# A change to a kernel

A Trainium2 kernel in raw Bass. Each change is traced through the code before it is run; then its result is given, and at the end why.

## The inputs

From the reference program:

~~~python
D_MODEL = 1024
BATCH = 1
SEQ = 256
DEPTH = 2
NORM_EPS = 1e-6
GLA_HEADS = 4
GLA_DV = D_MODEL // 8
GLA_DK = GLA_DV // 2
GLA_LOWRANK = 16
GLA_TAU = 16.0
GLA_CHUNK = 64
NSA_HEADS = 8
NSA_KV_GROUPS = 2
NSA_HEAD_DIM = D_MODEL // 16
CMP_BLOCK = 32
CMP_STRIDE = 16
CMP_HIDDEN = 4 * NSA_HEAD_DIM
SEL_BLOCK = 64
N_SELECT = 8
WINDOW = 512
Q_BLOCK = 128
D_INNER = 2 * D_MODEL
SSM_HEAD_DIM = 64
SSM_HEADS = D_INNER // SSM_HEAD_DIM
SSM_GROUPS = 4
SSM_STATE = 128
CONV_K = 4
SSM_CHUNK = 64
CONV_CH = D_INNER + 2 * SSM_GROUPS * SSM_STATE
FFN_DENSE = ((8 * D_MODEL // 3 + 127) // 128) * 128
N_EXPERTS = 8
TOP_K = 2
FFN_EXPERT = 7 * D_MODEL // 2
N_EVEN = (DEPTH + 1) // 2
N_ODD = DEPTH // 2
HYB_SPLITS = (GLA_HEADS * GLA_DK, GLA_HEADS * GLA_DK, GLA_HEADS * GLA_DV, GLA_LOWRANK, GLA_HEADS * GLA_DV,
              NSA_HEADS * NSA_HEAD_DIM, 6 * NSA_KV_GROUPS * NSA_HEAD_DIM, 3 * NSA_HEADS)
HYB_IN = sum(HYB_SPLITS)
SSM_SPLITS = (D_INNER, CONV_CH, SSM_HEADS)
def setup_inputs(seed=0):
    out = dict(first_inputs(seed))
    for name, value in second_inputs(seed + 1).items():
        if name != "x":
            out[name + "_2"] = value
    return out
def setup_inputs(seed=0):
    import zlib
    import numpy as np
    out = dict(_drawn_inputs(seed))
    spreads = {}
    factors = {'gla_gk_bias': 5.297,
     'nsa_cmp_pe': 4.675,
     'ssm_conv_b': 4.262,
     'ssm_d': 2.986,
     'pre_norm_gain_2': 2.835,
     'post_norm_gain_2': 3.711,
     'b_ada_2': 2.973}
    for name, (base, spread) in spreads.items():
        noise = np.random.default_rng([zlib.crc32(name.encode()), seed]).standard_normal(out[name].shape)
        drawn = base * np.exp(spread * noise) if base else spread * noise
        out[name] = __import__('jax').numpy.asarray(drawn.astype(out[name].dtype))
    for name, factor in factors.items():
        out[name] = (out[name] * factor).astype(out[name].dtype)
    return out
~~~

## The kernel

This version passes the check below. Parts that the changes do not touch are left out, as marked.

~~~python
import math
from collections import namedtuple
from contextlib import ExitStack, nullcontext
import numpy as np
import concourse.bass as bass
from concourse import mybir
F32 = mybir.dt.float32
F32R = mybir.dt.float32r
I32 = mybir.dt.int32
U32 = mybir.dt.uint32
ALU = mybir.AluOpType
ACT = mybir.ActivationFunctionType
AX = mybir.AxisListType
D = 1024
T = 256
NT = 2
KD = 8
EPS = 1e-6
NEG = -1e30
SLOT = 4096
RING = 6
HALF = 2048
QUARTER = 1024
# ... lines 24 to 28 left out
NI = EXPERT_TILES // 2
# ... lines 30 to 39 left out
    at, out = 0, {}
    for name, width in widths:
# ... lines 42 to 48 left out
    at, out = 0, {}
    for name, width in widths:
# ... lines 51 to 60 left out
    def tick(self, sem, name, by=1):
        n = self.reached.get(sem.name, 0) + by
        self.reached[sem.name] = n
        self.brought[name] = (sem, n)
        return sem, by
    def when(self, name):
        return (None, 1) if self.known is None else self.known[name]
# ... lines 68 to 77 left out
class Banks:
# ... lines 79 to 97 left out
        held, self.turn = self.turn[-n:], self.turn[:-n]
        return held
# ... lines 100 to 106 stand in the diff
    "row_spread", "row_copied", "mix_turned", "mix_rounded", "mix_split", "added",
    "proj_out_a", "proj_out_v", "proj_turned",
# ... lines 109 to 117 left out
    "over_landed0", "over_landed1", "over_turned", "over_tensor", "over_vector", "over_scalar",
# ... lines 119 to 122 left out
    def __init__(self, arena, at=0):
        self.arena, self.at = arena, at
# ... lines 125 to 137 left out
        self.S = Semaphores(*(ctx.enter_context(nc.semaphore(n)) for n in SEMAPHORES))
        self.ledger = Ledger()
        self.tick, self.when = self.ledger.tick, self.ledger.when
        CL, CW = const_layout()
        PL, PW = param_layout()
        def sb(name, shape, dt=F32):
            return ctx.enter_context(nc.sbuf_tensor(name, shape, dt))
        self.cst = sb("cst", [128, CW])
        self.par = sb("par", [128, PW])
        self.small = sb("small", [128, 800])
        self.X = sb("X", [128, NT, D])
# ... lines 149 to 156 left out
        self.macc = sb("macc", [128, 3 * D])
        self.mods = sb("mods", [128, 6, 24])
        self.st = sb("st", [128, 64])
# ... lines 160 to 166 left out
        self.C = {n: self.cst[:, a:a + w] for n, (a, w) in CL.items()}
# ... lines 168 to 179 left out
        self.E = MoeSpace(self)
        self.N = SecondSpace(self)
        self.norm_space = NormSpace(self.arena)
        A = Space(self.arena, self.norm_space.end + 2048)
        self.final_space = [A.get(D), A.get(4, 512)]
        self.stream = Stream(self)
# ... lines 186 to 193 left out
        self.squares = 0
# ... lines 195 to 197 left out
        self.xn = A.get(NT, D)
# ... lines 199 to 239 left out
        A.at = mark
# ... lines 241 to 258 left out
        self.sp, self.sp2 = A.get(NT, 32), A.get(NT, 32)
# ... lines 260 to 276 left out
        self.xn = A.get(NT, D)
        self.hx = k.arena[:, A.at:A.at + KD * T].rearrange("p (k n) -> p k n", k=KD)
        A.at = NormSpace(k.arena).end
# ... lines 280 to 284 left out
        after = A.at
# ... lines 286 to 293 left out
        A.at = after
        self.own = [A.get(HALF) for _ in range(2)]
# ... lines 296 to 313 left out
class Stream:
    def __init__(self, k):
        d = k.d
        self.halves, self.first, self.chunks, self.chunk_of = [], {}, [], {}
        self.back = []
        for i in range(6):
# ... lines 320 to 322 left out
            self.back += steps[0:3] + before + steps[3:] + late + [("sum", i, 0)] + [g for g in gates if g not in late]
        self.back += [("rest", 5, 0), ("rest", 5, 1), ("gates", 5, 0)]
        self.at = {}
# ... lines 326 to 334 stand in the diff
            if u + 1 < len(us):
                for j in range(us[u + 1][0] // 2, us[u + 1][0] // 2 + us[u + 1][1] // 2):
                    self.add_slots("dense_gu", d["dense_gu"], j, 1)
# ... lines 338 to 344 stand in the diff
        for q in range(N_EXP * NI + 2):
            if q < N_EXP * NI:
                self.add_slots("moe_gu", d["moe_gu"], q, 1)
# ... lines 348 to 367 stand in the diff
            self.chunks.append((src, width, freed))
def landed(k, key):
    c = k.stream.chunk_of[key]
    return k.landed[c % RING], 16 * (c // RING + 1), k.ring[c % RING]
# ... lines 372 to 382 stand in the diff
        if c == k.stream.chunk_of["half", k.stream.first["second0"]] + SPLITS + RING:
            over_sync(sp, k)
        if c >= RING:
            sp.wait_ge(*k.when(k.stream.chunks[c - RING][2]))
        sp.dma_start(k.ring[c % RING][:, 0:width], src).then_inc(k.landed[c % RING], 16)
    for t in range(NT):
        for c in range(2):
            sp.wait_ge(*k.when(f"s1.added{2 * t + c}"))
            sp.dma_start(k.out[t * 128:(t + 1) * 128, c * 512:(c + 1) * 512], k.X[:, t, c * 512:(c + 1) * 512]).then_inc(S.out_landed, 16)
    sp.wait_ge(S.out_landed, 64)
def split_scalar(a, k, upto):
    while k.at_half["scalar"] <= min(upto, len(k.stream.halves) - 1):
# ... lines 395 to 401 left out
        a.activation(k.high[m % SPLITS][:, 0:w], raw[:, 0:w], ACT.Copy).then_inc(k.S.half_rounded, 1)
def split_vector(v, k, upto):
    while k.at_half["vector"] <= min(upto, len(k.stream.halves) - 1):
        m = k.at_half["vector"]
        k.at_half["vector"] += 1
        src, w = k.stream.halves[m]
# ... lines 408 to 419 left out
def mm(pe, out, a, b, start=True, stop=True):
    return pe.matmul(out, a, b, start=start, stop=stop, skip_group_check=True)
# ... lines 422 to 429 left out
BACK_PAUSE = ("gate", 4, 2 * KD)
def back_vector(v, k):
# ... lines 432 to 436 left out
        return
# ... lines 438 to 444 stand in the diff
        m = k.macc[:, part * D:(part + 1) * D]
        v.wait_ge(sem, value)
        if n == 0:
            v.wait_ge(*when("c.silu" if i == 0 else f"mod{i - 1}.sum" if kind == "step" else f"mod{i - 1}.gates"))
            v.tensor_scalar(m, w[:, :], c, None, ALU.mult).then_inc(*tick(S.mod_stepped, f"mod{i}.step{r}"))
        else:
            v.wait_ge(*when(f"mod{i}.step{before}"))
            v.scalar_tensor_tensor(out=m, in0=w[:, :], scalar=c, in1=m, op0=ALU.mult, op1=ALU.add).then_inc(*tick(S.mod_stepped, f"mod{i}.step{r}"))
    elif kind == "sum":
        bank = k.banks[k.bank_of.get(f"mod{i}.sum", 0)]
        m = k.mods[:, i, 8:16]
        v.wait_ge(*when(f"mod{i}.sum"))
        v.tensor_tensor(k.mods[:, i, 0:16], bank[:, 0:16], bias[:, 0:16], ALU.add).then_inc(*tick(S.mod_ready, f"mod{i}.summed"))
        v.wait_ge(*when(f"mod{i}.summed"))
        v.scalar_tensor_tensor(out=m, in0=m, scalar=1.0, in1=k.V[f"n{i}"], op0=ALU.add, op1=ALU.mult).then_inc(*tick(S.mod_ready, f"mod{i}.ready"))
    else:
        bank = k.banks[k.bank_of.get(f"mod{i}.gates", 0)]
        m = k.mods[:, i, 16:24]
        v.wait_ge(*when(f"mod{i}.gates"))
        v.tensor_tensor(m, bank[:, 16:24], bias[:, 16:24], ALU.add).then_inc(*tick(S.mod_ready, f"mod{i}.{'gated' if i < 4 else 'biased'}"))
        if i >= 4:
            v.wait_ge(*when(f"mod{i}.biased"))
            v.tensor_tensor(m, m, k.V[f"post{i - 4}"], ALU.mult).then_inc(*tick(S.mod_ready, f"mod{i}.gated"))
def back_tensor(pe, k):
# ... lines 469 to 472 left out
    if kind in ("step", "gate", "rest"):
        return
    lo, hi, steps = (0, 16, f"mod{i}.step15") if kind == "sum" else (16, 24, f"mod{i}.step23")
# ... lines 476 to 488 stand in the diff
        step(e, k)
def newton_vector(v, k, name, y, v2, t0):
    S, tick, when = k.S, k.tick, k.when
    v.wait_ge(*when(f"{name}.root"))
    v.reciprocal(y, t0).then_inc(*tick(S.vector_step, f"{name}.b"))
    v.wait_ge(*when(f"{name}.b"))
    v.tensor_tensor(t0, y, v2, ALU.mult).then_inc(*tick(S.vector_step, f"{name}.c"))
    v.wait_ge(*when(f"{name}.c"))
    v.tensor_tensor(t0, t0, y, ALU.mult).then_inc(*tick(S.vector_step, f"{name}.d"))
    v.wait_ge(*when(f"{name}.d"))
    v.tensor_scalar(t0, t0, -0.5, 1.5, ALU.mult, ALU.add).then_inc(*tick(S.vector_step, f"{name}.e"))
    v.wait_ge(*when(f"{name}.e"))
    v.tensor_tensor(y, y, t0, ALU.mult).then_inc(*tick(S.vector_step, f"{name}.y"))
    v.wait_ge(*when(f"{name}.y"))
def root_scalar(a, k, name, t0, v2):
    a.wait_ge(*k.when(f"{name}.mean"))
    a.activation(t0, v2, ACT.Sqrt).then_inc(*k.tick(k.S.norm_rooted, f"{name}.root"))
def fill(pe, k, banks, n):
    bank = banks.borrow(pe, "fill")
# ... lines 508 to 510 left out
def norm_tensor(pe, k, i, banks):
# ... lines 512 to 522 left out
    if i == 0:
        pe.wait_ge(*k.when("mod0.step10"))
        fill(pe, k, k.banks_turn, 5)
        back_until(pe, k, "tensor", 0, "sum")
# ... lines 527 to 533 stand in the diff
        rows = slice(t * 128, (t + 1) * 128)
        bank = k.banks[k.bank_of.get(f"n{i}.{t}.0", 0)]
        a.wait_ge(*when(f"n{i}.turn{t}.0"))
        for j in range(4):
            a.activation(fulls[2 * t][:, j, :], bank[:, j * 128:(j + 1) * 128], ACT.Identity, bias=k.mods[:, i, j:j + 1],
                         scale=k.mods[:, i, 8 + j:9 + j]).then_inc(*tick(S.norm_filled_a, f"n{i}.full{t}.0"))
# ... lines 540 to 553 stand in the diff
        v.wait_ge(*when(f"n{i}.{t}.a"))
# ... lines 555 to 562 stand in the diff
        bank = k.banks[k.bank_of.get(f"n{i}.{t}.1", 0)]
        v.wait_ge(*when(f"n{i}.turn{t}.1"))
# ... lines 565 to 572 left out
def square(a, k, name, t, c, into):
    a.activation(into, k.X[:, t, c * 512:(c + 1) * 512], ACT.Square,
                 accum_out=k.st[:, 56 + 2 * t + c:57 + 2 * t + c]).then_inc(*k.tick(k.S.squared, f"{name}.squared{2 * t + c}"))
# ... lines 576 to 579 left out
        bank = k.banks_turn.take(pe, f"{name}.{c}", f"{name}.copied{c}")
# ... lines 581 to 586 left out
        bank = k.banks[k.bank_of.get(f"{name}.{c}", 0)]
# ... lines 588 to 593 left out
        bank = banks.take(pe, f"{name}.gate.{c}", f"{name}.gate.copied{c}")
# ... lines 595 to 656 left out
def hybrid_tensor(pe, k):
    S, when = k.S, k.when
# ... lines 659 to 665 left out
    for name, width in HYB_ITEMS:
        m = k.stream.at["hyb", name]
        outs = {}
        for q in range(4):
            w = [x.rearrange("p (k n) -> p k n", k=2) for x in half(pe, k, m + q)]
            for n in range(4 if name in FEATURES else 2):
# ... lines 672 to 674 left out
                for kk in range(2):
# ... lines 676 to 679 left out
                    else:
                        last = mm3(pe, outs[n][:, 0:width], [x[:, c, n * 128:(n + 1) * 128] for x in (k.hH, k.hL)], [x[:, kk, :] for x in w],
                                   c == 0, c == 7)
            last.then_inc(S.half_used, 1)
# ... lines 684 to 692 stand in the diff
    while live:
        advance(live)
        back_steps(pe, k, "tensor", 2, ("gates", 1, 0))
    k.back_banks = one
    pe.wait_ge(*when("hyb.low2"))
# ... lines 698 to 706 left out
    pe.wait_ge(*when("hyb.low6"))
    out_tail(pe, k, "hyb", [(m + c, k.rT, c) for c in range(4, 8)])
def item_freed(name, n):
    return (f"rest.vs{n}",) if name == "rest" else (f"{name}.moved{n}",)
# ... lines 711 to 717 stand in the diff
        for q in range(4):
# ... lines 719 to 722 left out
            advance(live)
# ... lines 724 to 729 stand in the diff
    while live:
        advance(live)
    a.activation(k.dtw3[:, :, 0:32], k.dtw[:, :, :], ACT.Copy).then_inc(*k.tick(k.S.small_split, "dtw.high"))
    a.activation(k.row3[:, :, 0:8], k.router, ACT.Copy).then_inc(*k.tick(k.S.small_split, "row3.high"))
    split_scalar(a, k, k.stream.first["hyb_out"] + 3 + SPLITS)
    squares_scalar(a, k, "hyb", k.stream.first["hyb_out"] + 8)
def item_scalar(a, k, name, banks):
    S, tick, Y = k.S, k.tick, k.Y
    if name == "kv":
        for g in range(2):
            a.activation(Y.vc2[0:64, g, :], banks[1][64 * g:64 * g + 64, 0:256], ACT.Copy).then_inc(*tick(S.proj_out_a, "kv.moved1"))
            a.activation(Y.vc2[64:128, g, 0:255], banks[1][64 * g:64 * g + 64, 1:256], ACT.Copy).then_inc(*tick(S.proj_out_a, "kv.moved1"))
        a.activation(Y.keys[:, 1, :], banks[1][:, 256:512], ACT.Copy).then_inc(*tick(S.proj_out_a, "kv.moved1"))
    elif name == "qb":
        a.activation(Y.qb[:, 2:4, :], banks[1][:, :].rearrange("p (a n) -> p a n", a=2), ACT.Copy, scale=0.125).then_inc(*tick(S.proj_out_a, "qb.moved1"))
    elif name == "rest":
        for t in range(NT):
            a.activation(Y.lr[:, t, :], banks[t][:, 256:272], ACT.Copy).then_inc(*tick(S.proj_out_a, f"rest.lr{t}"))
            a.activation(Y.gb[:, t, :], banks[t][:, 272:296], ACT.Exp, scale=-1.0).then_inc(*tick(S.proj_out_a, f"rest.exp{t}"))
    elif name == "qk":
        a.activation(Y.ka, banks[1][:, :].rearrange("p (a n) -> p a n", a=2), ACT.Copy).then_inc(*tick(S.proj_out_a, "qk.moved1"))
    elif name == "va":
        a.activation(Y.va[:, 1, :], banks[1][:, :], ACT.Copy).then_inc(*tick(S.proj_out_a, "va.moved1"))
# ... lines 753 to 755 left out
def hybrid_vector(v, k):
# ... lines 757 to 763 stand in the diff
        for q in range(4):
# ... lines 765 to 769 left out
            back_steps(v, k, "vector", HYB_BACK[name])
# ... lines 771 to 776 stand in the diff
    while live:
        advance(live)
        back_steps(v, k, "vector", 2, ("gates", 1, 0))
    v.wait_ge(*k.when("dtw.high"))
    v.tensor_tensor(k.dtw3[:, :, 32:64], k.dtw[:, :, :], k.dtw3[:, :, 0:32], ALU.subtract).then_inc(*k.tick(k.S.vector_step, "dtw.low"))
    v.wait_ge(*k.when("row3.high"))
    v.tensor_tensor(k.row3[:, :, 8:16], k.router, k.row3[:, :, 0:8], ALU.subtract).then_inc(*k.tick(k.S.vector_step, "row3.low"))
# ... lines 784 to 788 left out
    S, tick, when, Y = k.S, k.tick, k.when, k.Y
# ... lines 790 to 809 left out
        bank = banks.take(pe, f"{name}.mix{c}", f"{name}.low{c}")
# ... lines 811 to 819 left out
        bank = k.banks[k.bank_of.get(f"{name}.mix{c}", 0)]
# ... lines 821 to 825 left out
        bank = k.banks[k.bank_of.get(f"{name}.mix{c}", 0)]
# ... lines 827 to 834 left out
    S, tick, when, Y = k.S, k.tick, k.when, k.Y
    bank = banks.take(pe, "gla.lr", "gla.lrT")
    for t in range(NT):
        pe.wait_ge(*when(f"rest.lr{t}"))
        last = turn(pe, k, bank[0:16, t * 128:(t + 1) * 128], Y.lr[:, t, :])
    last.then_inc(*tick(S.gla_tensor, "gla.lr"))
    yield
    bank = banks.take(pe, "gla.z", "gla.z")
    pe.wait_ge(*when("gla.lrT"))
    for j in range(2):
        last = mm(pe, bank[:, j * 256:(j + 1) * 256], k.gkup[:, j * 128:(j + 1) * 128], Y.lrT[0:16, :])
# ... lines 846 to 848 left out
    bank = banks.take(pe, "gla.ke", "gla.kem")
# ... lines 850 to 857 left out
        bank = banks.take(pe, f"gla.att{t}", f"gla.bounded{t}")
# ... lines 859 to 871 left out
        bank = banks.take(pe, f"gla.state{t}", f"gla.kept{t + 1}")
# ... lines 873 to 882 left out
        bank = banks.take(pe, f"gla.out{t}", f"gla.squared{4 * t + 3}")
# ... lines 884 to 900 left out
    yield from mix_tensor(pe, k, "hyb", Y.mix, (0, 2), after, ("gla.done0", "gla.done1"))
def gla_scalar(a, k):
    S, tick, when, Y = k.S, k.tick, k.when, k.Y
# ... lines 904 to 906 left out
    a.activation(lf, lf, ACT.Exp, scale=-1.0).then_inc(*tick(S.gla_scalar, "gla.exp"))
# ... lines 908 to 912 left out
    for n in range(4):
        s = slice(64 * n, 64 * n + 64)
        for j in range(2):
            a.activation(Y.ke[:, j, s], Y.z[:, j, s], ACT.Exp, bias=Y.z[:, j, 64 * n + 63:64 * n + 64],
                         scale=-1.0).then_inc(*tick(S.gla_scalar, "gla.toend"))
    a.activation(Y.eb, Y.z, ACT.Exp).then_inc(*tick(S.gla_scalar, "gla.eb"))
    a.activation(lf, zf, ACT.Exp, scale=-1.0).then_inc(*tick(S.gla_scalar, "gla.down"))
# ... lines 920 to 927 left out
        bank = k.banks[k.bank_of.get(f"gla.out{t}", 0)]
# ... lines 929 to 940 left out
def gla_vector(v, k):
    S, tick, when, Y = k.S, k.tick, k.when, k.Y
# ... lines 943 to 947 left out
    bank = k.banks[k.bank_of.get("gla.z", 0)]
# ... lines 949 to 975 left out
        bank = k.banks[k.bank_of.get(f"gla.att{t}", 0)]
# ... lines 977 to 985 left out
    for t in range(NT):
        bank = k.banks[k.bank_of.get(f"gla.state{t}", 0)]
        v.wait_ge(*when(f"gla.stated{t}"))
        for n in (2 * t, 2 * t + 1)[0:2 - t]:
            src = bank[:, 256 * (n % 2):256 * (n % 2) + 256].rearrange("p (a b) -> p a b", a=2)
# ... lines 991 to 1021 left out
    S, tick, when, Y = k.S, k.tick, k.when, k.Y
# ... lines 1023 to 1027 left out
            sem, value, w = landed(k, ("cmp", j, q))
# ... lines 1029 to 1034 left out
    bank = banks.take(pe, "cmp.hid", "cmp.hid")
    for c in range(4):
        last = turn(pe, k, bank[:, 32 * c:32 * c + 30], Y.flat_h[0:30, 128 * c:128 * c + 128], 30)
# ... lines 1038 to 1040 left out
    bank = banks.take(pe, "cmp.kv", "cmp.kcT", "cmp.vcm")
# ... lines 1042 to 1046 left out
        last = mm(pe, bank[0:120, 64:128], Y.four[:, h, :], k.cmp2[:, 1, h, :], h == 0, h == 1)
    last.then_inc(*tick(S.cmp_tensor, "cmp.valued"))
    yield
    bank = banks.take(pe, "cmp.s", "cmp.biased")
# ... lines 1051 to 1062 left out
    bank = banks.take(pe, "cmp.p", "cmp.moved")
    pe.wait_ge(*when("cmp.kept"))
    for t in range(NT):
        last = turn(pe, k, bank[0:120, t * 128:(t + 1) * 128], Y.pc[:, t, :])
# ... lines 1067 to 1070 left out
        bank = banks.take(pe, f"cmp.o{t}", f"cmp.done{t}")
# ... lines 1072 to 1076 left out
    yield from gate_tensor(pe, k, "hyb", 0, banks)
def compressed_scalar(a, k):
    S, tick, when, Y = k.S, k.tick, k.when, k.Y
    yield from idle(8)
    a.wait_ge(*when("cmp.used1.3"))
    a.activation(Y.flat_h[0:30, :], k.banks[k.bank_of.get("cmp.flat", 0)][0:30, :], ACT.Copy).then_inc(*tick(S.cmp_scalar, "cmp.flat"))
# ... lines 1083 to 1085 left out
    a.activation(Y.htm, Y.htm, ACT.Exp, scale=-2.0 * math.sqrt(2.0 / math.pi)).then_inc(*tick(S.cmp_scalar, "cmp.exp"))
# ... lines 1087 to 1093 left out
    a.activation(Y.pcT[0:120, :, :], k.banks[k.bank_of.get("cmp.p", 0)][0:120, 0:256].rearrange("p (a b) -> p a b", a=2),
                 ACT.Copy).then_inc(*tick(S.cmp_scalar, "cmp.moved"))
    yield
    yield from idle(3)
    yield from gate_scalar(a, k, "hyb", Y.gate)
def compressed_vector(v, k):
    S, tick, when, Y = k.S, k.tick, k.when, k.Y
# ... lines 1101 to 1107 stand in the diff
                v.wait_ge(*when("cmp.used0.3"))
            else:
                v.wait_ge(*when("kv.moved1"))
                v.wait_ge(*when("kv.moved0"))
            for g in range(2):
                for q in range(2):
                    v.tensor_tensor(Y.win[:, 8 * q:8 * q + 8, 15 * g:15 * g + 15], windows(Y.kc2 if j == 0 else Y.vc2, g, q),
                                    pe_[:, j, 8 * q:8 * q + 8].unsqueeze(2).broadcast_to([128, 8, 15]), ALU.add).then_inc(*tick(S.cmp_vector, f"cmp.win{j}"))
        if n < 9:
            yield
    bank = k.banks[k.bank_of.get("cmp.hid", 0)]
# ... lines 1119 to 1139 left out
    bank = k.banks[k.bank_of.get("cmp.kv", 0)]
# ... lines 1141 to 1184 left out
    S, tick, when = k.S, k.tick, k.when
# ... lines 1186 to 1217 left out
def attend_scalar(a, k, name, A, branches, pairs, before=None):
    S, tick, when = k.S, k.tick, k.when
# ... lines 1220 to 1241 left out
def attend_vector(v, k, name, A, branches, pairs, table, slope, finish, before=None):
    S, tick, when = k.S, k.tick, k.when
# ... lines 1244 to 1276 left out
    Y, when = k.Y, k.when
# ... lines 1278 to 1287 left out
    yield from mix_tensor(pe, k, "hyb", Y.mix, (4, 6), banks, ("nsa.done1.0", "nsa.done1.1"))
# ... lines 1289 to 1292 left out
    S, tick, when, Y = k.S, k.tick, k.when, k.Y
# ... lines 1294 to 1308 left out
def dense_tensor(pe, k):
    S, tick, when = k.S, k.tick, k.when
# ... lines 1311 to 1318 left out
    for u in range(-1, len(us)):
        if u + 1 < len(us):
            for it in range(us[u + 1][1] // 2):
                j = us[u + 1][0] // 2 + it
                outs = [turns.take(pe, f"up{j}.{q}", f"up{j}.gated{q}") for q in range(2)]
                for part in range(4):
                    hi, lo = (x.rearrange("p (k n) -> p k n", k=2) for x in half(pe, k, k.stream.at["dense_gu", j] + part))
                    for q in range(2):
                        for r in range(2):
                            c = 256 * r + 128 * q
                            for kk in range(2):
                                n = 2 * part + kk
# ... lines 1331 to 1337 stand in the diff
                fill(pe, k, turns, 2)
            pe.wait_ge(*when(f"act{f + nt - 1}.low"))
            for kk in range(nt):
                m = k.stream.at["dense_down", f // 2 + kk // 2] + kk % 2
# ... lines 1342 to 1353 left out
def up_scalar(a, k, j):
    S, tick, when = k.S, k.tick, k.when
    a.wait_ge(S.half_used, k.stream.at["dense_gu", j] + 4)
    for q in range(2):
        n = 2 * j + q
        bank = k.banks[k.bank_of.get(f"up{j}.{q}", 0)]
# ... lines 1360 to 1370 left out
    S, tick, when = k.S, k.tick, k.when
    for q in range(2):
        n = 2 * j + q
        bank = k.banks[k.bank_of.get(f"up{j}.{q}", 0)]
# ... lines 1375 to 1407 left out
def dense_vector(v, k):
# ... lines 1409 to 1412 left out
    for u in range(-1, len(us)):
        if u + 1 < len(us):
            for it in range(us[u + 1][1] // 2):
                j = us[u + 1][0] // 2 + it
                for part in range(4):
                    split_vector(v, k, k.stream.at["dense_gu", j] + part + SPLITS)
# ... lines 1419 to 1425 stand in the diff
                if f + kk >= DENSE_TILES - 4:
                    break
                split_vector(v, k, k.stream.at["dense_down", f // 2 + kk // 2] + kk % 2 + SPLITS)
# ... lines 1429 to 1436 left out
def mamba_tensor(pe, k):
    S, tick, when, M = k.S, k.tick, k.when, k.M
    halves, beside = k.banks_turn.only(0, 1, 2, 3), k.banks_turn.only(4, 5, 6, 7)
# ... lines 1440 to 1487 left out
    S, tick, when, M = k.S, k.tick, k.when, k.M
# ... lines 1489 to 1514 left out
    S, tick, when, M = k.S, k.tick, k.when, k.M
# ... lines 1516 to 1542 left out
    S, tick, when, M = k.S, k.tick, k.when, k.M
    bank = banks.take(pe, "dt", "dt.in")
# ... lines 1545 to 1553 left out
    bank = banks.take(pe, "cum", "dt.toend")
# ... lines 1555 to 1557 left out
    mm(pe, bank[:, 64:96], k.C["ones"], M.a[:, 0, :]).then_inc(*tick(S.dt_tensor, "dt.cum"))
# ... lines 1559 to 1561 left out
    S, tick, when, M = k.S, k.tick, k.when, k.M
    a.wait_ge(*when("dt.abs"))
    a.activation(M.sp2, M.sp2, ACT.Exp, scale=-1.0).then_inc(*tick(S.dt_scalar, "dt.exp"))
# ... lines 1565 to 1573 left out
    S, tick, when, M = k.S, k.tick, k.when, k.M
# ... lines 1575 to 1590 left out
    bank = k.banks[k.bank_of.get("cum", 0)]
# ... lines 1592 to 1610 left out
    S, tick, when = k.S, k.tick, k.when
# ... lines 1612 to 1620 left out
def conv_scalar(a, k, j):
    S, tick, when, M = k.S, k.tick, k.when, k.M
# ... lines 1623 to 1625 left out
    for q, (f, n) in enumerate(conv_features(j)):
# ... lines 1627 to 1632 left out
        a.activation(conv_slot(k, f), bank, ACT.Identity, bias=k.V["convb"][:, f:f + 1],
                     scale=cw[:, f, 3:4]).then_inc(*tick(S.conv_in, f"ssm{j}.moved{q // 2}"))
    for i in range(7):
# ... lines 1636 to 1647 left out
        if 0 <= i - 1 < 4:
            dst = conv_slot(k, f)
# ... lines 1650 to 1652 left out
def conv_vector(v, k, j):
# ... lines 1654 to 1656 left out
    for i in range(7):
        if i < 4:
            f, m = features[i]
            dst = conv_slot(k, f)
# ... lines 1661 to 1713 left out
def scan_scalar(a, k):
    S, tick, when, M = k.S, k.tick, k.when, k.M
    for s in range(SCAN_STEPS):
# ... lines 1717 to 1732 left out
        if g is not None and r >= 2:
# ... lines 1734 to 1737 left out
            for j in range(2):
                f = 2 * (r - 2) + j
                a.activation(M.y[g][0][:, f, :], bank[:, j * 256:(j + 1) * 256], ACT.Copy,
                             scale=k.V["gnorm"][:, 4 * g + f:4 * g + f + 1]).then_inc(*tick(S.ssd_rounded, f"y{g}.high{r - 2}"))
# ... lines 1742 to 1813 left out
def moe_tensor(pe, k):
# ... lines 1815 to 1826 left out
    for q in range(n_items + 2):
        e, it = q // NI, q % NI
# ... lines 1829 to 1871 left out
def moe_scalar(a, k):
# ... lines 1873 to 1880 left out
    for q in range(n_items + 2):
        e, it = q // NI, q % NI
# ... lines 1883 to 1906 left out
def moe_vector(v, k):
# ... lines 1908 to 1915 left out
    for q in range(n_items + 2):
        e, it = q // NI, q % NI
# ... lines 1918 to 2053 left out
def gather_scalar(a, k, e):
# ... lines 2055 to 2057 left out
    for q in range(2):
# ... lines 2059 to 2063 left out
        for j in range(4):
            c = 4 * q + j
            a.activation(E.fulls[q][:, j, :], bank[:, j * CAP:(j + 1) * CAP], ACT.Identity, bias=k.mods[:, 3, c:c + 1],
                         scale=k.mods[:, 3, 8 + c:9 + c]).then_inc(*tick(S.gather_filled, f"hg{e}.full{q}"))
# ... lines 2068 to 2135 left out
def scatter_tensor(pe, k, e, t):
    S, tick, when, E = k.S, k.tick, k.when, k.E
    pe.wait_ge(*when(f"gates{e}.moved"))
    for c in range(2):
        bank = k.banks_turn.take(pe, f"sc{e}.{t}.{c}", f"sc{e}.{t}.added{c}")
        pe.wait_ge(*when(f"y{e}.{c}"))
        mm(pe, bank[:, :], E.combT[e % 2][:, t, :], E.y[e % 2][:, c * 512:(c + 1) * 512]).then_inc(*tick(S.scattered, f"sc{e}.{t}.spread{c}"))
# ... lines 2143 to 2151 left out
def over_sync(sp, k):
    S, E, d = k.S, k.E, k.d
    sp.wait_ge(S.stages_ended, k.over_fence)
    value = sp.value_load(k.flag[0:1, 0:1], min_val=0, max_val=2 * T)
    with sp.If(value > 0):
        for e in range(N_EXP):
            for n, (_, src) in enumerate(over_pieces(d, e)):
# ... lines 2159 to 2173 stand in the diff
    value = pe.value_load(k.flag[0:1, 0:1], min_val=0, max_val=2 * T)
    with pe.If(value > 0):
# ... lines 2176 to 2181 left out
        for e in range(N_EXP):
            for n, ((kind, i, h), _) in enumerate(over_pieces(k.d, e)):
                c = 42 * e + n
                pe.wait_ge((S.over_landed0, S.over_landed1)[c % 2], 16 * (c // 2 + 1))
# ... lines 2186 to 2263 left out
def final_vector(v, k):
    S, tick, when = k.S, k.tick, k.when
    for t in range(NT):
        v2, y, t0 = (k.st[:, n + t:n + t + 1] for n in (34, 36, 38))
# ... lines 2268 to 2308 left out
def second_tensor(pe, k, l):
    S, tick, when, N = k.S, k.tick, k.when, k.N
    halves, beside = k.banks_turn.only(0, 1, 2, 3), k.banks_turn.only(6, 7)
# ... lines 2312 to 2387 left out
def second_scalar(a, k, l):
# ... lines 2389 to 2391 left out
    for part in range(2):
        name = f"s{l}.{part}"
        for i in range(4):
# ... lines 2395 to 2399 left out
            if i < 3:
                dst = N.v if i == 2 else N.qkv[i]
# ... lines 2402 to 2444 left out
def second_vector(v, k, l):
# ... lines 2446 to 2448 left out
    for part in range(2):
        name = f"s{l}.{part}"
        for i in range(4):
# ... lines 2452 to 2459 left out
            if i < 3:
                dst = N.v if i == 2 else N.qkv[i]
# ... lines 2462 to 2477 left out
    for t in range(NT):
        vv, t0, yy = (k.st[:, n + 8 * t:n + 8 * t + 1] for n in (34, 35, 36))
# ... lines 2480 to 2511 left out
def second_attend_vector(v, k, l, part):
# ... lines 2513 to 2536 left out
    for c in (4 * part, 4 * part + 2):
        v.wait_ge(*when(f"s{l}.high{c}"))
        v.tensor_tensor(k.rT[1][:, c:c + 2, :], k.banks[k.bank_of.get(f"s{l}.mix{c}", 0)][:, :].rearrange("p (a b) -> p a b", a=2),
                        k.rT[0][:, c:c + 2, :], ALU.subtract).then_inc(*tick(S.mix_split, f"s{l}.low{c}"))
# ... lines 2541 to 2547 stand in the diff
    moe_tensor(pe, k)
# ... lines 2549 to 2551 left out
def on_vector(v, k):
    S, tick, when = k.S, k.tick, k.when
    ex, sc = k.st[:, 0:16], k.st[:, 16:32]
    v.wait_ge(S.params_landed, 16)
    v.wait_ge(*when("c.exp"))
    v.tensor_scalar(ex, ex, 1.0, None, ALU.add).then_inc(*tick(S.vector_step, "c.one"))
    v.wait_ge(*when("c.one"))
    v.reciprocal(ex, ex).then_inc(*tick(S.vector_step, "c.sigmoid"))
    v.wait_ge(*when("c.sigmoid"))
    v.tensor_tensor(sc, k.par[:, 0:16], ex, ALU.mult).then_inc(*tick(S.vector_step, "c.silu"))
# ... lines 2562 to 2567 left out
        second_vector(v, k, l)
def on_scalar(a, k):
# ... lines 2570 to 2576 stand in the diff
                a.wait_ge(*when(f"x.squared{c}"))
            square(a, k, "x", t, c, k.arena[:, c * 512:(c + 1) * 512])
# ... lines 2579 to 2602 left out
def constants():
# ... lines 2604 to 2613 left out
    up = p[:, None] <= p[None, :]
# ... lines 2615 to 2640 left out
def by_k(w):
    return w.reshape(8, 128, -1).transpose(1, 0, 2)
# ... lines 2643 to 2645 left out
def down_items(w, tiles):
    n = (tiles + 3) // 4
    t = w.reshape(tiles, 128, D)
# ... lines 2649 to 2654 stand in the diff
    a["x"] = g["x"][0]
    a["cst"] = constants()
    mod_w = [g["hyb_mod_w"][0], g["dense_mod_w"][0], g["ssm_mod_w"][0], g["moe_mod_w"][0], g["w_ada_2"][0], g["w_ada_2"][1]]
    mod_b = [g["hyb_mod_b"][0], g["dense_mod_b"][0], g["ssm_mod_b"][0], g["moe_mod_b"][0], g["b_ada_2"][0], g["b_ada_2"][1]]
    norms = [g["hyb_norm"][0], g["dense_norm"][0], g["ssm_norm"][0], g["moe_norm"][0], g["pre_norm_gain_2"][0],
# ... lines 2660 to 2666 stand in the diff
    cols.append(g["ssm_conv_w"][0].T.reshape(24, 128, 4).transpose(1, 0, 2).reshape(128, 96))
    cols += [fm(g["ssm_conv_b"][0]), fm(g["ssm_gate_norm"][0])]
    cols.append(g["nsa_cmp_pe"][0].reshape(2, 16, 128).transpose(2, 0, 1).reshape(128, 32))
# ... lines 2670 to 2679 left out
    a["pos"] = g["positions_2"][0].astype(np.int32).reshape(2, 128).T
    w = g["hyb_w_in"][0]
    q, k, v, lr, r, qb, kv, gb = np.split(w, [256, 512, 1024, 1040, 1552, 2064, 2832], axis=1)
# ... lines 2683 to 2689 stand in the diff
    a["dense_down"] = down_items(g["dense_w_down"][0], DENSE_TILES)
    w = g["ssm_w_in"][0]
    a["ssm_w_in"] = w[:, 0:5120].reshape(8, 128, 10, 512).transpose(2, 1, 0, 3).reshape(10, 128, SLOT)
    a["dtw"] = by_k(w[:, 5120:5152])
    a["ssm_w_out"] = down_items(g["ssm_w_out"][0], 16).reshape(4, 128, SLOT)
    a["moe_gu"] = np.concatenate([gu_items(g["moe_w_gu"][0, e], EXPERT_TILES) for e in range(N_EXP)])
# ... lines 2696 to 2701 stand in the diff
    from concourse import mybir as _mybir
    from concourse.bass_utils import run_bass_kernel_spmd as _run
# ... lines 2704 to 2712 left out
~~~

## The check

Each version is built for the chip and then run in the instruction-level simulator with its race detector on. The run must end, and the outputs must be finite and agree with the reference within bounds. A version can fail by a data race, a semaphore race, a deadlock, NaN or inf, wrong values, a read of memory that it has not written, or a refusal by the build. The simulator fills memory that was never written with NaN and refuses most reads of bytes that still belong to an earlier tile.

## Change 1, to the kernel above

~~~diff
--- before.py
+++ after.py
@@ -100,7 +100,7 @@
     def give(self, held):
         self.turn += held
 SEMAPHORES = (
-    "params_landed", "first_landed", "start_landed", "raw_landed0", "raw_landed1", "raw_landed2", "raw_landed3", "raw_landed4", "raw_landed5",
+    "params_landed", "x_landed", "tables_landed", "start_landed", "raw_landed0", "raw_landed1", "raw_landed2", "raw_landed3", "raw_landed4", "raw_landed5",
     "half_rounded", "half_split", "half_used", "vector_step", "scalar_step", "stages_ended",
     "mod_stepped", "mod_summed", "mod_ready", "small_split",
     "squared", "norm_scaled", "norm_rooted", "norm_turned", "norm_filled_a", "norm_filled_v", "h_rounded", "h_split",
@@ -326,9 +326,9 @@
         at = 0
         for name, n in HYB_ITEMS:
             self.at["hyb", name] = len(self.halves)
-            for q in range(2):
-                self.add("hyb", d["hyb_w_in"][:, at + 4 * n * q:at + 4 * n * (q + 1)], 4 * n)
-            at += 8 * n
+            for q in range(4):
+                self.add("hyb", d["hyb_w_in"][at:at + 256 * n].rearrange("(p n) -> p n", p=128), 2 * n)
+                at += 256 * n
         self.add_slots("hyb_out", d["hyb_w_out"], 0, 2)
         us = units(DENSE_TILES)
         for u in range(-1, len(us)):
@@ -338,7 +338,8 @@
             if u >= 0:
                 for q in range(us[u][1] // 2):
                     self.at["dense_down", us[u][0] // 2 + q] = len(self.halves)
-                    self.add("dense_down", d["dense_down"][u * 128:(u + 1) * 128, q * HALF:(q + 1) * HALF])
+                    for h in range(2):
+                        self.add("dense_down", d["dense_down"][u, 2 * q + h])
         for j in SSM_ORDER:
             self.add_slots("ssm", d["ssm_w_in"], j, 1)
         self.add_slots("ssm_out", d["ssm_w_out"], 0, 4)
@@ -348,20 +349,19 @@
             if q % 2 == 1 and q >= 3:
                 u = (q - 3) // 2
                 self.at["moe_down", u] = len(self.halves)
-                for h in range(2):
-                    self.add("moe_down", d["moe_down"][u * 128:(u + 1) * 128, h * HALF:(h + 1) * HALF])
+                for h in range(4):
+                    self.add("moe_down", d["moe_down"][u, h])
         for l in range(2):
             self.add_slots(f"second{l}", d["w_in2"], 8 * l, 8)
             self.add_slots(f"second_out{l}", d["w_out2"], 2 * l, 2)
-    def add(self, name, src, width=HALF):
+    def add(self, name, src, width=QUARTER):
         self.first.setdefault(name, len(self.halves))
-        w = width // 2
-        self.halves += [(src[:, 0:w], w), (src[:, w:width], w)]
+        self.halves.append((src, width))
     def add_slots(self, name, src, j, n):
         for i in range(j, j + n):
             self.at[name, i] = len(self.halves)
-            for q in range(2):
-                self.add(name, src[i, :, HALF * q:HALF * (q + 1)])
+            for q in range(4):
+                self.add(name, src[i, q])
     def ask(self, key, src, width, freed):
         if key not in self.chunk_of:
             self.chunk_of[key] = len(self.chunks)
@@ -372,11 +372,11 @@
 def on_sync(sp, k):
     S, d = k.S, k.d
     sp.dma_start(k.par[:, :], d["par"]).then_inc(S.params_landed, 16)
+    sp.dma_start(k.X[:, :, :], d["x"].rearrange("(t p) n -> p t n", p=128)).then_inc(S.x_landed, 16)
     for c, (src, width, freed) in enumerate(k.stream.chunks):
         if c == RING:
-            for dst, src_ in ((k.X[:, :, :], d["x"].rearrange("(t p) n -> p t n", p=128)), (k.cst[:, 0:512], d["cst"][:, 0:512])):
-                sp.dma_start(dst, src_).then_inc(S.first_landed, 16)
-        if c == 2 * KD:
+            sp.dma_start(k.cst[:, 0:512], d["cst"][:, 0:512]).then_inc(S.tables_landed, 16)
+        if c == 2 * KD + 10:
             for dst, src_ in ((k.cst[:, 512:], d["cst"][:, 512:]), (k.small[:, :], d["small"]), (k.postok[:, :], d["pos"]),
                               (k.dtw[:, :, :], d["dtw"])):
                 sp.dma_start(dst, src_).then_inc(S.start_landed, 16)
@@ -438,7 +438,7 @@
     S, tick, when = k.S, k.tick, k.when
     mod, bias = k.d["mod"][i], k.V[f"b{i}"]
     if kind in ("step", "gate"):
-        k.stream.ask(("mod", i, r), mod[:, r * QUARTER:(r + 1) * QUARTER], QUARTER, f"mod{i}.step{r}")
+        k.stream.ask(("mod", i, r), mod[r], QUARTER, f"mod{i}.step{r}")
         sem, value, w = landed(k, ("mod", i, r))
         n, part, before = (r // 2, r % 2, r - 2) if kind == "step" else (r - 2 * KD, 2, r - 1)
         c = k.st[:, mod_col(i) + n:mod_col(i) + n + 1]
@@ -476,13 +476,15 @@
     bank = k.back_banks.borrow(pe, f"mod{i}.{kind}" if kind == "sum" else f"mod{i}.gates", f"mod{i}.summed" if kind == "sum" else f"mod{i}.gated")
     pe.wait_ge(*k.when(steps))
     for j in range(lo, hi):
-        last = mm(pe, bank[:, j:j + 1], k.macc[:, j * 128:(j + 1) * 128], k.C["ones"][:, 0:1])
+        last = mm(pe, bank[:, j:j + 128], k.macc[:, j * 128:(j + 1) * 128], k.C["ones"])
     last.then_inc(*k.tick(k.S.mod_summed, f"mod{i}.sum" if kind == "sum" else f"mod{i}.gates"))
 def back_steps(e, k, name, n, limit=None):
     step = back_tensor if name == "tensor" else back_vector
     for _ in range(n):
         if limit is None or k.at_back[name] < k.stream.back.index(limit):
             step(e, k)
+def dense_back(e, k, name, part):
+    back_steps(e, k, name, (0, 2, 1, 1)[part], BACK_PAUSE)
 def back_until(e, k, name, i, kind):
     step = back_tensor if name == "tensor" else back_vector
     while k.at_back[name] <= k.stream.back.index((kind, i, 0)):
@@ -527,7 +529,9 @@
 def norm_scalar(a, k, i):
     S, tick, when = k.S, k.tick, k.when
     fulls = k.norm_space.fulls
-    for t in range(NT):
+    if i == 0:
+        first_norm_scalar(a, k)
+    for t in range(NT if i > 0 else 0):
         root_scalar(a, k, f"n{i}.{t}", k.st[:, 38 + t:39 + t], k.st[:, 34 + t:35 + t])
     a.wait_ge(*when(f"mod{i}.ready"))
     for t in range(NT):
@@ -540,14 +544,27 @@
         for h in range(2):
             a.wait_ge(*when(f"n{i}.full{t}.{h}"))
             a.activation(k.hH[:, 4 * h:4 * h + 4, rows], fulls[2 * t + h], ACT.Copy).then_inc(*tick(S.h_rounded, f"n{i}.high{t}.{h}"))
+def first_norm_vector(v, k):
+    S, tick, when = k.S, k.tick, k.when
+    squares = k.st[:, 56:60].rearrange("p (t c) -> p t c", c=2)
+    v2, y, t0 = (k.st[:, n:n + 2] for n in (34, 36, 38))
+    v.wait_ge(*when("x.squared3"))
+    v.tensor_tensor(v2.unsqueeze(2), squares[:, :, 0:1], squares[:, :, 1:2], ALU.add).then_inc(*tick(S.vector_step, "n0.a"))
+    v.wait_ge(*when("n0.a"))
+    v.tensor_scalar(v2, v2, 1.0 / D, EPS, ALU.mult, ALU.add).then_inc(*tick(S.vector_step, "n0.mean"))
+    newton_vector(v, k, "n0", y, v2, t0)
+def first_norm_scalar(a, k):
+    root_scalar(a, k, "n0", k.st[:, 38:40], k.st[:, 34:36])
+    a.wait_ge(*k.when("n0.y"))
+    for t in range(NT):
+        a.activation(k.norm_space.xn[:, t, :], k.X[:, t, :], ACT.Copy, scale=k.st[:, 36 + t:37 + t]).then_inc(*k.tick(k.S.norm_scaled, f"n0.x{t}"))
 def norm_vector(v, k, i, before):
-    if i == 0:
-        back_steps(v, k, "vector", 10)
-    else:
-        back_until(v, k, "vector", i, "sum")
     S, tick, when = k.S, k.tick, k.when
     xn, fulls = k.norm_space.xn, k.norm_space.fulls
-    for t in range(NT):
+    if i == 0:
+        first_norm_vector(v, k)
+    back_until(v, k, "vector", i, "sum")
+    for t in range(NT if i > 0 else 0):
         v2, y, t0 = (k.st[:, n + t:n + t + 1] for n in (34, 36, 38))
         v.wait_ge(*when(f"{before}.squared{2 * t + 1}"))
         v.tensor_tensor(v2, k.st[:, 56 + 2 * t:57 + 2 * t], k.st[:, 57 + 2 * t:58 + 2 * t], ALU.add).then_inc(*tick(S.vector_step, f"n{i}.{t}.a"))
@@ -555,8 +572,6 @@
         v.tensor_scalar(v2, v2, 1.0 / D, EPS, ALU.mult, ALU.add).then_inc(*tick(S.vector_step, f"n{i}.{t}.mean"))
         newton_vector(v, k, f"n{i}.{t}", y, v2, t0)
         v.tensor_scalar(xn[:, t, :], k.X[:, t, :], y, None, ALU.mult).then_inc(*tick(S.norm_scaled, f"n{i}.x{t}"))
-    if i == 0:
-        back_until(v, k, "vector", 0, "sum")
     v.wait_ge(*when(f"mod{i}.ready"))
     for t in range(NT):
         rows = slice(t * 128, (t + 1) * 128)
@@ -684,9 +699,9 @@
             advance(live)
             back_steps(pe, k, "tensor", HYB_BACK[name])
         if name == "kv":
-            pe.wait_ge(S.start_landed, 64)
             live.append(compressed_tensor(pe, k, one))
         elif name == "qb":
+            pe.wait_ge(S.start_landed, 64)
             live.append(hybrid_attend_tensor(pe, k, pairs))
         elif name == "rest":
             live.append(gla_tensor(pe, k, linear, one))
@@ -711,7 +726,6 @@
 def hybrid_scalar(a, k):
     norm_scalar(a, k, 0)
     split_scalar(a, k, SPLITS - 1)
-    a.wait_ge(k.S.start_landed, 64)
     live = []
     for name, _ in HYB_ITEMS:
         m = k.stream.at["hyb", name]
@@ -724,6 +738,7 @@
         if name == "kv":
             live.append(compressed_scalar(a, k))
         elif name == "qb":
+            a.wait_ge(k.S.start_landed, 64)
             live.append(hybrid_attend_scalar(a, k))
         elif name == "rest":
             live.append(gla_scalar(a, k))
@@ -757,7 +772,6 @@
     Y = k.Y
     norm_vector(v, k, 0, "x")
     split_vector(v, k, SPLITS - 1)
-    v.wait_ge(k.S.start_landed, 64)
     live = []
     for name, _ in HYB_ITEMS:
         m = k.stream.at["hyb", name]
@@ -771,6 +785,7 @@
         if name == "kv":
             live.append(compressed_vector(v, k))
         elif name == "qb":
+            v.wait_ge(k.S.start_landed, 64)
             live.append(hybrid_attend_vector(v, k))
         elif name == "rest":
             live.append(gla_vector(v, k))
@@ -1101,7 +1116,7 @@
     pe_ = k.V["pe"].rearrange("p (j m) -> p j m", j=2)
     for n in range(10):
         if n < 8:
-            k.stream.ask(("cmp", n // 4, n % 4), k.d["cmp_w1"][n // 4, :, QUARTER * (n % 4):QUARTER * (n % 4 + 1)], QUARTER, f"cmp.used{n // 4}.{n % 4}")
+            k.stream.ask(("cmp", n // 4, n % 4), k.d["cmp_w1"][n // 4, n % 4], QUARTER, f"cmp.used{n // 4}.{n % 4}")
         if n == 0 or n == 4:
             j = n // 4
             if j == 1:
@@ -1331,7 +1346,7 @@
                                 last = mm3(pe, outs[q][:, 256 * r:256 * r + 256], [x[:, kk, c:c + 128] for x in (hi, lo)],
                                            [x[:, n, :] for x in (k.hH, k.hL)], n == 0 and r == 0, n == 7)
                     last.then_inc(k.S.half_used, 1)
-                    back_steps(pe, k, "tensor", 1, BACK_PAUSE)
+                    dense_back(pe, k, "tensor", part)
         if u >= 0:
             f, nt = us[u]
             if u == len(us) - 1:
@@ -1419,7 +1434,7 @@
                     if part == 0 and done < j:
                         up_vector(v, k, done)
                         done += 1
-                    back_steps(v, k, "vector", 1, BACK_PAUSE)
+                    dense_back(v, k, "vector", part)
         if u >= 0:
             f, nt = us[u]
             for kk in range(nt):
@@ -2159,15 +2174,15 @@
                 c = 42 * e + n
                 if c >= 2:
                     sp.wait_ge(S.over_tensor, c - 1)
-                sp.dma_start(E.own[c % 2][:, :], src).then_inc((S.over_landed0, S.over_landed1)[c % 2], 16)
+                sp.dma_start(E.own[c % 2].rearrange("p (q n) -> p q n", q=2), src.rearrange("q p n -> p q n")).then_inc((S.over_landed0, S.over_landed1)[c % 2], 16)
 def over_pieces(d, e):
     pieces = []
     for u in range(-1, 7):
         if u + 1 < 7:
-            pieces += [(("up", 2 * (u + 1) + it, h), d["moe_gu"][14 * e + 2 * (u + 1) + it, :, HALF * h:HALF * (h + 1)])
+            pieces += [(("up", 2 * (u + 1) + it, h), d["moe_gu"][14 * e + 2 * (u + 1) + it, 2 * h:2 * h + 2])
                        for it in range(2) for h in range(2)]
         if u >= 0:
-            pieces += [(("down", u, h), d["moe_down"][(7 * e + u) * 128:(7 * e + u + 1) * 128, HALF * h:HALF * (h + 1)]) for h in range(2)]
+            pieces += [(("down", u, h), d["moe_down"][7 * e + u, 2 * h:2 * h + 2]) for h in range(2)]
     return pieces
 def over_tensor(pe, k):
     S, tick, when, E = k.S, k.tick, k.when, k.E
@@ -2541,7 +2556,7 @@
         yield
 def on_tensor(pe, k):
     pe.wait_ge(k.S.params_landed, 16)
-    pe.wait_ge(k.S.first_landed, 32)
+    pe.wait_ge(k.S.tables_landed, 16)
     hybrid_tensor(pe, k)
     dense_tensor(pe, k)
     mamba_tensor(pe, k)
@@ -2570,7 +2585,7 @@
     S, tick, when = k.S, k.tick, k.when
     a.wait_ge(S.params_landed, 16)
     a.activation(k.st[:, 0:16], k.par[:, 0:16], ACT.Exp, scale=-1.0).then_inc(*tick(S.scalar_step, "c.exp"))
-    a.wait_ge(S.first_landed, 32)
+    a.wait_ge(S.x_landed, 16)
     for t in range(NT):
         for c in range(2):
             if t == 1:
@@ -2649,6 +2664,9 @@
     if tiles % 4:
         t = np.concatenate([t, np.zeros((4 * n - tiles, 128, D), w.dtype)])
     return t.reshape(n, 4, 128, D).transpose(0, 2, 1, 3).reshape(n * 128, SLOT)
+def in_pieces(w, n):
+    j, p, width = w.shape
+    return w.reshape(j, p, n, width // n).transpose(0, 2, 1, 3)
 def layout(i):
     g = {k: np.asarray(v) for k, v in i.items()}
     a = {}
@@ -2660,7 +2678,7 @@
              g["pre_norm_gain_2"][1]]
     for j in range(6):
         w = mod_w[j].reshape(8, 128, 3, D).transpose(1, 0, 2, 3)
-        a[f"mod{j}"] = np.concatenate([w[:, :, 0:2].reshape(128, -1), w[:, :, 2].reshape(128, -1)], 1)
+        a[f"mod{j}"] = in_pieces(np.concatenate([w[:, :, 0:2].reshape(128, -1), w[:, :, 2].reshape(128, -1)], 1)[None], 24)[0]
     cols = [fm(g["c"][0]), fm(g["c_2"][0])] + [fm(b) for b in mod_b] + [fm(n) for n in norms]
     cols += [fm(g["post_norm_gain_2"][0]), fm(g["post_norm_gain_2"][1]), fm(g["final_norm"]), fm(g["gla_out_norm"][0])]
     cols.append(fm(g["gla_gk_bias"][0]))
@@ -2683,7 +2701,7 @@
     qb = qb.reshape(D, 2, 4, 64).transpose(0, 2, 1, 3).reshape(D, 512)
     kvs = [kv[:, 128 * j:128 * j + 128] for j in range(6)]
     groups = [[kvs[0], kvs[2], kvs[1], kvs[4]], [qb], [kvs[3], kvs[5], lr, gb], [q, k], [v], [r]]
-    a["hyb_w_in"] = np.concatenate([by_k(np.concatenate(gr, 1)).reshape(128, -1) for gr in groups], 1)
+    a["hyb_w_in"] = np.concatenate([in_pieces(by_k(np.concatenate(gr, 1)).reshape(1, 128, -1), 4).ravel() for gr in groups])
     a["cmp_w1"] = g["nsa_cmp_w1"][0].reshape(2, 16, 128, 256).transpose(0, 2, 1, 3).reshape(2, 128, SLOT)
     a["hyb_w_out"] = down_items(g["hyb_w_out"][0], 8).reshape(2, 128, SLOT)
     a["dense_gu"] = gu_items(g["dense_w_gu"][0], DENSE_TILES)
@@ -2696,6 +2714,8 @@
     a["moe_down"] = np.concatenate([down_items(g["moe_w_down"][0, e], EXPERT_TILES) for e in range(N_EXP)])
     a["w_in2"] = np.concatenate([g["w_in_2"][l].reshape(8, 128, 8, 512).transpose(2, 1, 0, 3).reshape(8, 128, SLOT) for l in range(2)])
     a["w_out2"] = np.concatenate([down_items(g["w_out_2"][l], 8).reshape(2, 128, SLOT) for l in range(2)])
+    for n in ("cmp_w1", "hyb_w_out", "dense_gu", "dense_down", "ssm_w_in", "ssm_w_out", "moe_gu", "moe_down", "w_in2", "w_out2"):
+        a[n] = in_pieces(a[n].reshape(-1, 128, SLOT), 4)
     return {n: np.ascontiguousarray(v) for n, v in a.items()}
 def kernel(**inputs):
     import concourse.bacc as _bacc
~~~

### Trace

1. Hunks in order.
 - Semaphore list: `first_landed` becomes `x_landed` and `tables_landed`.
 - Stream: `add` takes one quarter piece; the `hyb_w_in`, `dense_down` and `moe_down` indices change.
 - `on_sync`: X is loaded before the chunks, cst[0:512] at c == 6, the start loads at c == 26.
 - `mod[r]` pieces.
 - `back_tensor`: output `bank[:, j:j + 128]`, moving operand all of `ones`.
 - `dense_back` spreads back steps 0, 2, 1, 1.
 - Norm 0: statistics for both tiles at once on Vector; the scaling into `xn` moves to Scalar on `norm_scaled`.
 - `start_landed` waits move to item "qb".
 - `cmp_w1`, `over_pieces` and the overflow DMA use pieces.
 - `on_tensor` and `on_scalar` wait on the new semaphores.
 - `layout`: `in_pieces`.

2. Do the pieces name the same bytes? `in_pieces` turns [J,128,4096] into [J,4,128,1024], and `src[i, q]` is columns 1024q to 1024q+1023. The old `add` cut each 2048 half in two, giving the same four. For `hyb_w_in`, an item of width n gives 128 x 8n, four pieces of 128 x 2n, each 256n elements flat; `at += 256 * n` walks them. `mod` has 24 pieces of 1024, r from 0 to 23. `dense_down[u, 2 * q + h]` and `moe_down[7 * e + u, 2 * h:2 * h + 2]` match the old column ranges. The overflow source [2,128,1024] rearranged to p q n equals the view of `own`, [128,2,1024]. All agree.

3. Do overlapping matmul outputs spoil the mod sums? For "sum", j runs 0 to 15: columns 0..127, then 1..128, up to 15..142. Each has start=True, so it overwrites. Column j is last written by matmul j, because matmul j+1 starts at j+1. For the gates, columns 16..150 are written and 16:24 read. The last column is below 512, so one bank holds it. The Trainium skill's PSUM page says `first_mm` clears bits and not data, and matmul writes land in issue order, so column 15 of the first loop and 16..23 of the second hold the right sums. `ones` is used as a full 128-wide stationary operand at `mm(pe, bank[:, 64:96], k.C["ones"], ...)`, so its width suffices. The bank is borrowed until `summed` or `gated`.

4. Can start loads at c == 26 deadlock? Before chunk 25 the sync queue waits for chunk 19 to be freed. Chunks 0..15 are mod 0's steps; 16 onward are the first halves and interleaved steps. Vector reaches the new wait only after the eight halves of "kv" and "qb" and four `compressed_vector` trips, so chunk 19 is asked for ahead of the wait. Compressed Vector trips 0..3 use `k.V["pe"]`, a param column; Scalar idles eight trips. No start-load read is visible before "qb".

5. Who orders X and cst? Scalar waits `x_landed` 16 before `square`. Vector waits `x.squared3`, so its later X accesses follow. PE waits `tables_landed` 16. Any use of `first_landed` in left-out lines cannot be seen.

6. Norm 0 statistics: `v2.unsqueeze(2)` is [128,2,1], and so are `squares[:, :, 0:1]` and `[:, :, 1:2]` from columns 56..59. Mean, root on 38:40 and Newton on 36:38 follow the names n0.a, n0.mean, n0.root, n0.y. Scalar waits n0.y before scaling. The values are right, and the square scratch in the arena is finished before `xn` is written.

7. What count does `n0.x0` carry? Scalar ticks `k.S.norm_scaled` for `n0.x{t}`; Vector still does `.then_inc(*tick(S.norm_scaled, f"n{i}.x{t}"))` for i > 0. The ledger is `n = self.reached.get(sem.name, 0) + by`, then `self.brought[name] = (sem, n)`. The number follows the order in which the Python traces the engine programs, not run time. Before the change one engine owned this semaphore and trace order equalled run order. Other shared stages are split by engine, such as `norm_filled_a` and `norm_filled_v`, or `proj_out_a` and `proj_out_v`.

8. Which program is traced first? The driver is left out, but printed lines constrain it. `landed` does `c = k.stream.chunk_of[key]` with no default. The "cmp" and "mod" keys are asked inside `compressed_vector` and `back_vector`; PE calls `landed(k, ("cmp", j, q))`. So Vector is traced before PE in the first pass. For Scalar: `split_scalar` reads raw halves, whose slot comes from `chunk_of["half", m]`. Were Scalar to trace first and ask for those, every half would take a chunk number below the mod chunks. `on_sync` loads in chunk order over six slots, while Vector needs mod 0 before any split, so that program could not run. Vector therefore traces before Scalar. Each `on_*` runs its whole program, with no stage interleaving visible.

9. Numbers with Vector first: n1.x0 = 1, n1.x1 = 2, n2 gives 3 and 4, n3 gives 5 and 6. Then Scalar: n0.x0 = 7, n0.x1 = 8. At run time Scalar increments twice, so the semaphore holds 2. The turn of `xn` for norm 0 on PE must await `n0.x0`; its wait line is among left-out lines 512 to 522, but that name is the only signal for those bytes. It needs 7. The other increments come from Vector's norm 1, which needs the hybrid block's output from PE. PE never passes, `n0.turn0` never comes, and Scalar and Vector stop behind it.

10. Could later ticks rescue it? No: `when` returns the recorded pair from `known`, and nothing printed renumbers it. `dense_back` totals 0+2+1+1 = 4 per item on both engines, same as before.

11. Weighing: data layout, mod sums and moved loads close. The fault is `norm_scaled` ticked from two separately traced programs; the ledger hands norm 0 counts that belong after norm 3. It is met at the first transpose of norm 0, on every schedule, given the trace order inferred in step 8. The forecast is a hang; the remaining doubt is the unprinted driver order.

Verdict before the run: it deadlocks (chance of passing: 24 in 100).

### Result

The version deadlocked.

~~~text
DeadlockException: Deadlock detected!
simulate(): machine quiescent with 43 timeline(s) still parked — deadlock:
  core 0 I-16844: parked on SemWait { wait: SyncWait { sync_type: semaphore, id: 117, ant_name: Some("mod_summed"), wait_mode: sem_ge_imm, wait_value: Some(1), wait_reg: None }, receive_overhead_ns: 7 }
  core 0 I-22238: parked on SemWait { wait: SyncWait { sync_type: semaphore, id: 118, ant_name: Some("mod_ready"), wait_mode: sem_ge_imm, wait_value: Some(2), wait_reg: None }, receive_overhead_ns: 4 }
  core 0 I-27265: parked on SemWait { wait: SyncWait { sync_type: semaphore, id: 126, ant_name: Some("h_rounded"), wait_mode: sem_ge_imm, wait_value: Some(16), wait_reg: None }, receive_overhead_ns: 35 }
  core 0 I-27310: parked on SemWait { wait: SyncWait { sync_type: semaphore, id: 111, ant_name: Some("half_split"), wait_mode: sem_ge_imm, wait_value: Some(1), wait_reg: None }, receive_overhead_ns: 0 }
  core 0 I-55: parked on SemWait { wait: SyncWait { sync_type: semaphore, id: 121, ant_name: Some("norm_scaled"), wait_mode: sem_ge_imm, wait_value: Some(11), wait_reg: None }, receive_overhead_ns: 29 }
[cut]
~~~

## Trying a fix

Step 9 found this fault. I-55 waits for `norm_scaled` 11, the count given to `n0.x0`; likely ten Vector ticks precede it, not six. The waits on `mod_summed` 1 and `mod_ready` 2 stand behind it. The scaling on Scalar needs a semaphore that Scalar alone raises; `norm_rooted` is one.

~~~diff
--- before.py
+++ after.py
@@ -558,5 +558,5 @@
     a.wait_ge(*k.when("n0.y"))
     for t in range(NT):
-        a.activation(k.norm_space.xn[:, t, :], k.X[:, t, :], ACT.Copy, scale=k.st[:, 36 + t:37 + t]).then_inc(*k.tick(k.S.norm_scaled, f"n0.x{t}"))
+        a.activation(k.norm_space.xn[:, t, :], k.X[:, t, :], ACT.Copy, scale=k.st[:, 36 + t:37 + t]).then_inc(*k.tick(k.S.norm_rooted, f"n0.x{t}"))
 def norm_vector(v, k, i, before):
     S, tick, when = k.S, k.tick, k.when
~~~

`n0.root` becomes 1 and `n0.x0` and `n0.x1` become 2 and 3, all raised by Scalar in trace order, and `norm_scaled` is left to Vector. The wait for the root is safe, because `n0.x0` follows `n0.y`, which follows that wait. No semaphore is added. The risks are an unprinted tick of `norm_rooted` on another engine and a second fault that the hang hid, such as a start table read before item "qb". Chance of passing: 80 in 100.

The patched version passed the check.

The pass confirms that a Scalar-raised count ends the hang, and the moved loads, wide mod matmuls and pieces pass together; none was tested alone. The patched version was not run on a chip. "`norm_rooted` is one" and the counts 1, 2 and 3 rest partly on left-out lines: the only printed tick of it is in `root_scalar`. The scaling stays on Scalar, so the patch cures the fault and gives up no part of the change.

## Why change 1 failed

The ledger gives the rule. `n = self.reached.get(sem.name, 0) + by` numbers increments in the order in which the engine programs are built, so a semaphore raised by two engines holds the right counts only where run time keeps that order. Before the change Vector alone raised this one in the printed lines, and its build order was its run order.

The wait cannot be met by the program itself, so a chip would hang too (not run); the hang page of the Trainium skill lists unsatisfiable semaphore waits as a cause.

The trace in hindsight. The forecast was right. Steps 7 to 9 decided it.

Step 9 is false in "n0.x0 = 7, n0.x1 = 8" and "It needs 7": the message prints 11, so `n0.x1` would be 12. It counted only six of Vector's ticks; four more were counted ahead of Scalar's two, likely in the second layers.

Step 8's build order was inferred, since the driver is left out, and step 9 took the wait from left-out lines; a recorded 11 settles that ticks of other norms came first. Step 4's early trips rest partly on unseen lines.

To carry over. When a change moves an increment to another engine, check whether the old engine still increments that semaphore and whether its counts are assigned in build order; if both hold and run time does not keep the build order, the two engines' increments need separate semaphores or counts that follow the run order. A semaphore that the new engine alone raises is the plain way.
